# A change to a kernel

A Trainium2 kernel in raw Bass. Each change is traced through the code before it is run; then its result is given, and at the end why.

## The inputs

From the reference program:

~~~python
D_MODEL = 1024
BATCH = 1
SEQ = 1024
DEPTH = 2
DEC_BATCH = 8
DEC_SEQ = 1
PAST_LEN = 4096
PAGE_SIZE = 128
MIX_W = D_MODEL
MLA_V = 128
MLA_W = D_MODEL // 2
MLA_HEADS = MLA_W // MLA_V
MLA_NOPE = 128
MLA_ROPE = 64
MLA_QK = MLA_NOPE + MLA_ROPE
Q_LORA = (3 * D_MODEL) // 8
KV_LORA = D_MODEL // 4
ROPE_THETA = 10000.0
ATTN_SCALE = MLA_QK ** -0.5
Q_BLOCK = 128
RWKV_W = D_MODEL // 4
RWKV_HEAD = 64
RWKV_HEADS = RWKV_W // RWKV_HEAD
DECAY_LORA = 64
ICLR_LORA = 64
SHIFT_W = 3 * RWKV_W + DECAY_LORA + ICLR_LORA
GN_EPS = 64e-5
GM_W = D_MODEL // 4
GM_GROUPS = 4
GM_GROUP_W = GM_W // GM_GROUPS
CHUNK = 128
IN_SPLITS = (Q_LORA, KV_LORA, MLA_ROPE, MLA_W, SHIFT_W, RWKV_W, GM_W, GM_W, GM_W)
IN_W = Q_LORA + KV_LORA + MLA_ROPE + MLA_W + SHIFT_W + RWKV_W + 3 * GM_W
RMS_EPS = 1e-6
kernel_name = "hybrid_mla_rwkv7_gmlp_step"
F32 = jnp.float32
~~~

The reference program's inputs, by name, type and shape:

~~~text
x_prompt: float32 [1, 1024, 1024]
x_sample: float32 [8, 1, 1024]
c_prompt: float32 [1, 1024]
c_sample: float32 [8, 1024]
cache_ckv: float32 [2, 320, 128, 256]
cache_kpe: float32 [2, 320, 128, 64]
page_table: int32 [8, 32]
state_wkv: float32 [2, 8, 4, 64, 64]
state_shift: float32 [2, 8, 896]
w_ada: float32 [2, 1024, 3072]
b_ada: float32 [2, 3072]
norm_pre_g: float32 [2, 1024]
norm_post_g: float32 [2, 1024]
w_in: float32 [2, 1024, 3136]
q_norm_g: float32 [2, 384]
kv_norm_g: float32 [2, 256]
w_uq: float32 [2, 384, 4, 192]
w_uk: float32 [2, 256, 4, 128]
w_uv: float32 [2, 256, 4, 128]
rw_mu: float32 [2, 896]
rw_w0: float32 [2, 256]
rw_w_decay_up: float32 [2, 64, 256]
rw_a0: float32 [2, 256]
rw_w_a_up: float32 [2, 64, 256]
rw_k_k: float32 [2, 256]
rw_k_a: float32 [2, 256]
rw_r_k: float32 [2, 4, 64]
rw_lnx_g: float32 [2, 256]
rw_lnx_b: float32 [2, 256]
gm_ln_g: float32 [2, 256]
gm_ln_b: float32 [2, 256]
gm_w_s: float32 [2, 4, 128, 128]
gm_b_s: float32 [2, 4, 128]
w_out: float32 [2, 1024, 1024]
~~~

## The kernel

This version passes the check below. Parts that the changes do not touch are left out, as marked.

~~~python
from contextlib import ExitStack
import numpy as np
import concourse.bass as bass
from concourse import mybir
F32 = mybir.dt.float32
I32 = mybir.dt.int32
ALU = mybir.AluOpType
ACT = mybir.ActivationFunctionType
AX = mybir.AxisListType
P = 128
D = 1024
KT = D // P
S = 1024
NS = 8
T = S + NS
NT = S // P
DEPTH = 2
H = 4
QL, KVL, RP = 384, 256, 64
QT_, NV_ = QL // P, 68
# ... lines 21 to 25 left out
CH = T // 3
V_BADA, V_PRE, V_POST, V_QN, V_MU, V_W0, V_A0, V_KK, V_KA, V_RK, V_LG, V_LB, V_W00, V_B0 = (
    0, 24, 32, 40, 43, 50, 52, 54, 56, 58, 60, 62, 64, 66)
C_ID, C_NEG, C_HALF, C_ONE, C_SU, C_IU, C_LEV, C_ROPE = 0, 128, 256, 384, 512, 640, 768, 768 + 7 * 128
LEVELS = 7
NCONST = C_ROPE + 9 * 96
# ... lines 32 to 39 left out
def constants():
# ... lines 41 to 52 left out
    half = RP // 2
# ... lines 54 to 62 left out
def bass_hybrid_trunk(nc, a):
    with ExitStack() as ctx:
# ... lines 65 to 67 left out
        def sem(name):
            s = ctx.enter_context(nc.semaphore(name))
            sems.append(s)
            return s
        PB = ctx.enter_context(nc.psum_tensor("PB", [P, 8, 512], F32))
        R0 = sb("R0", [P, 8 * T])
        R1 = sb("R1", [P, 4 * 1032])
        R2 = sb("R2", [P, 10 * T])
        R3 = sb("R3", [P, 15416])
        R4 = sb("R4", [P, 7 * (T + 1)])
        WUQ = sb("WUQ", [P, 2304])
        CST = sb("CST", [P, NCONST])
        cT = sb("cT", [P, KT, 9])
        vec = sb("vec", [P, NV_])
        modT = sb("modT", [P, 24, 9])
# ... lines 83 to 89 left out
        rup = sb("rup", [P, 256])
# ... lines 91 to 99 left out
        ident = CST[:, C_ID:C_ID + P]
        ones = CST[:, C_ONE:C_ONE + P]
        half = CST[:, C_HALF:C_HALF + P]
        rope = CST[:, C_ROPE:].rearrange("p (t c) -> p t c", c=96)
        mixT = R0[:].rearrange("p (k t) -> p k t", t=T)
        hT = R2[:, 0:8 * T].rearrange("p (k t) -> p k t", t=T)
# ... lines 106 to 113 stand in the diff
        kT = R3[:, 6192:6192 + 4096].rearrange("p (h t) -> p h t", t=S)
        vv = R3[:, 10288:10288 + 4096].rearrange("p (t c) -> p t c", c=512)
        wkv_in = R3[:, 6192:6192 + 2560].rearrange("p (k c) -> p k c", c=KVW)
# ... lines 117 to 121 left out
        kpeo = R4[:, 5976:5976 + 9 * P].rearrange("p (t c) -> p t c", c=P)
        uT = R4[:, 0:2 * T].rearrange("p (k t) -> p k t", t=T)
        wuk = R0[:, 4 * T:4 * T + 1024].rearrange("p (k c) -> p k c", c=512)
# ... lines 125 to 150 stand in the diff
            lay = bass.ds(layer, 1)
            def dram(name):
                ap = a[name][lay]
                names = " ".join("abcdef"[:len(ap.shape) - 2])
                return ap.rearrange(f"o p {names} -> (o p) {names}")
# ... lines 156 to 161 stand in the diff
            xn_ready = sem("xn_ready")
# ... lines 163 to 166 left out
            ss = small[:, 0:9]
# ... lines 168 to 194 stand in the diff
                            tr = pe.transpose(PB[:, 1 + n % 4, j * P:(j + 1) * P], xt[:, hf * 4 + j, k * P:(k + 1) * P], ident)
                        tr.then_inc(tr_full, 1)
                    for k in range(KT):
                        tr = pe.transpose(PB[:, 5, k * NS:(k + 1) * NS], xt[0:NS, NT, k * P:(k + 1) * P], ident[0:NS, 0:NS])
                    tr.then_inc(tr_full, 1)
                @block.gpsimd
                def _(pool):
                    pool.wait_ge(ms_ready, 1)
# ... lines 203 to 208 stand in the diff
                    for t in range(9):
# ... lines 210 to 218 stand in the diff
                                             ALU.add, ALU.mult).then_inc(mod_ready, 1)
                    dve.drain()
                    for n in range(16):
                        k, hf = n // 2, n % 2
                        if k % 2 == 1:
                            dve.wait_ge(tr_full, n + 1)
                            dve.tensor_scalar(hT[:, k, hf * 512:(hf + 1) * 512], PB[:, 1 + n % 4, :], sc1[:, k, 0:1],
                                              modT[:, k, 0:1], ALU.mult, ALU.add).then_inc(tr_dve, 1)
                    dve.wait_ge(tr_full, 17)
                    hs = hT[:, :, S:T]
                    dve.tensor_tensor(hs, PB[:, 5, 0:64].rearrange("p (k c) -> p k c", c=NS), sc1[:, :, 1:9], ALU.mult)
                    dve.drain()
# ... lines 231 to 240 stand in the diff
                        if k % 2 == 0:
                            act.wait_ge(tr_full, n + 1)
                            act.activation(hT[:, k, hf * 512:(hf + 1) * 512], PB[:, 1 + n % 4, :], ACT.Identity,
                                           bias=modT[:, k, 0:1], scale=sc1[:, k, 0:1]).then_inc(tr_act, 1)
# ... lines 245 to 250 stand in the diff
            sm_full = sem("sm_full")
# ... lines 252 to 267 left out
            scq, nscq = small[:, 123:131], small[:, 131:139]
# ... lines 269 to 287 left out
            bigbank = lambda n: PB[:, 3 * (bigno[n] % 2):3 * (bigno[n] % 2) + 3, 0:CH]
            smlbank = lambda *n: PB[:, 6 + smlno[n] % 2, :]
# ... lines 290 to 296 stand in the diff
                            if name[:2] == "gv":
                                sp.wait_ge(sm_full, smlno[("gv", 8)] + 1)
# ... lines 299 to 304 stand in the diff
                            sp.dma_start(wuv, dram("w_uv")).then_inc(s_w, 16)
                            sp.dma_start(wukT, dram("w_ukT")).then_inc(s_w, 16)
                            sp.dma_start(wsT[:], dram("gm_ws")).then_inc(s_w, 16)
                            sp.dma_start(rup[:], dram("rw_up")).then_inc(s_w, 16)
                            sp.dma_start(shs[:], dram("state_shift")).then_inc(s_w, 16)
                            sp.dma_start(kvg[:], a["kv_norm_g"][lay].broadcast_to([P, KVL])).then_inc(s_w, 16)
                            sp.dma_start(lng[:], a["gm_ln_g"][lay].broadcast_to([P, 256])).then_inc(s_w, 16)
                            sp.dma_start(lnb[:], a["gm_ln_b"][lay].broadcast_to([P, 256])).then_inc(s_w, 16)
                            for f in range(2):
# ... lines 314 to 319 stand in the diff
                            sp.dma_start(a["ckv"][lay, S:T].rearrange("o p c -> (o p) c"), kvraw[0:NS, NT, 0:KVL]).then_inc(s_out, 16)
# ... lines 321 to 326 stand in the diff
                    sp.wait_ge(s_out, 96)
                @block.tensor
                def _(pe):
# ... lines 330 to 346 left out
                    pe.wait_ge(s_wkv, 16)
# ... lines 348 to 510 left out
                def _(dve):
# ... lines 512 to 550 left out
                    def turned(t):
                        full("qt", t)
                        dve.tensor_copy(qpeT[:, :, cols(t)], smlbank("qt", t)[:, 0:256].rearrange("p (f c) -> p f c", f=2)[:, :, 0:rows(t)]).then_inc(sm_free, 1)
# ... lines 554 to 590 left out
                    for t in range(8):
                        full("z", t)
                        dve.tensor_tensor(zt[:, t % 2], smlbank("z", t)[:, 0:256].rearrange("p (f c) -> p f c", f=2), bsB[:], ALU.add).then_inc(sm_free, 1)
# ... lines 594 to 604 left out
            ex_done = sem("ex_done")
            pr_ready = sem("pr_ready")
            pt_full = sem("pt_full")
            pt_done = sem("pt_done")
            pv_full = sem("pv_full")
            pv_done = sem("pv_done")
            df_done = sem("df_done")
            mx_done = sem("mx_done")
            kr_done = sem("kr_done")
            sq_done = sem("sq_done")
            ru_full = sem("ru_full")
            ra_done = sem("ra_done")
            rd_done = sem("rd_done")
            kk_done = sem("kk_done")
            b_done = sem("b_done")
            rk_done = sem("rk_done")
# ... lines 621 to 628 stand in the diff
            mxr, nbr = small[:, 139:171], small[:, 171:203]
# ... lines 630 to 642 stand in the diff
                    sp.dma_start(dram("shift"), pT[:, :, S:T + 1]).then_inc(s_sh, 16)
                    sp.wait_ge(s_sh, 16)
                @block.tensor
                def _(pe):
                    def scores(n):
# ... lines 648 to 749 stand in the diff
                        act.activation(e0[:, f, :], cmid[:, f, :], ACT.Exp, scale=KAPPA)
                        act.activation(ecol[:, f, 0, :], cmid[:, f, :], ACT.Exp, scale=-KAPPA)
# ... lines 752 to 757 stand in the diff
                    pool.drain()
                    for j in range(7):
                        if j >= 4:
                            pool.wait_ge(mx_done, j - 3)
                        pool.tensor_tensor(X[:, j % 4, 0:S], pT[:, j, 0:S], pT[:, j, 1:S + 1], ALU.subtract)
                        pool.tensor_tensor(X[:, j % 4, S:T], shs[:, j, :], pT[:, j, S + 1:T + 1], ALU.subtract).then_inc(df_done, 1)
                    for f in range(2):
                        pool.wait_ge(kr_done, f + 1)
                        pool.wait_ge(mx_done, 7)
# ... lines 767 to 773 stand in the diff
                    for f in range(2):
                        pool.wait_ge(ea_done, 2 * f + 1)
                        pool.tensor_tensor(A2[:, f, 0:S], A2[:, f, 0:S], X[:, 2 + f, 0:S], ALU.mult)
                    pool.drain()
                @block.vector
                def _(dve):
# ... lines 780 to 787 stand in the diff
                        dve.drain()
                        dve.tensor_tensor(nbr[:, n:n + 1], mxr[:, n:n + 1], nscq[:, i:i + 1], ALU.mult).then_inc(nb_ready, 1)
                    def normalise(n):
                        i = n // H
# ... lines 792 to 799 stand in the diff
                        m = mixT[:, h, i * P:(i + 1) * P]
                        dve.tensor_tensor(m, PB[:, 6, 0:P], m, ALU.mult).then_inc(pv_done, 1)
                    def mix(j):
                        dve.wait_ge(df_done, j + 1)
                        dve.wait_ge(s_sh, 16)
                        dve.scalar_tensor_tensor(q_(j), X[:, j % 4, :], vec[:, V_MU + j:V_MU + j + 1], q_(j), ALU.mult, ALU.add).then_inc(mx_done, 1)
                    def key_gain(f):
# ... lines 807 to 813 stand in the diff
                        dve.reciprocal(x, x)
# ... lines 815 to 862 stand in the diff
                        dve.tensor_tensor(q_(2 + f)[:, 0:S], q_(2 + f)[:, 0:S], X[:, 2 + f, 0:S], ALU.mult)
                        kk3 = A1[:, f, 0:S].rearrange("p (i t) -> p i t", t=P)
# ... lines 865 to 870 stand in the diff
# ... lines 871 to 1542 left out
def layout(i):
# ... lines 1544 to 1549 left out
    rowsk = lambda x: x.reshape(DEPTH, -1, P, x.shape[-1]).transpose(0, 2, 1, 3)
    win = rowsk(f("w_in"))
    uq = f("w_uq")
    return {
        "consts": constants(),
        "x_prompt": f("x_prompt")[0], "x_sample": f("x_sample")[:, 0],
        "cT": np.concatenate([f("c_prompt"), f("c_sample")]).reshape(9, KT, P).transpose(2, 1, 0),
        "page_table": f("page_table").reshape(1, -1),
# ... lines 1558 to 1564 stand in the diff
        "w_uk": rowsk(f("w_uk").reshape(DEPTH, KVL, -1)), "w_uv": rowsk(f("w_uv").reshape(DEPTH, KVL, -1)),
# ... lines 1566 to 1593 left out
~~~

## The check

Each version is built for the chip and then run in the instruction-level simulator with its race detector on. The run must end, and the outputs must be finite and agree with the reference within bounds. A version can fail by a data race, a semaphore race, a deadlock, NaN or inf, wrong values, a read of memory that it has not written, or a refusal by the build. The simulator fills memory that was never written with NaN and refuses most reads of bytes that still belong to an earlier tile.

## Change 1, to the kernel above

~~~diff
--- before.py
+++ after.py
@@ -106,8 +106,7 @@
         xt = R3[:, 0:9 * D].rearrange("p (t d) -> p t d", d=D)
         ring = R1[:, 0:4096].rearrange("p (s k c) -> p s k c", s=4, c=P)
         pT = R4[:].rearrange("p (j t) -> p j t", t=T + 1)
-        ada = ([R0[:, i * 2048:(i + 1) * 2048] for i in range(4)] + [R1[:, 0:2048], R1[:, 2048:4096]]
-               + [R4[:, i * 2048:(i + 1) * 2048] for i in range(3)])
+        ada = [R0[:, 0:3072], R0[:, 3072:6144], R4[:, 0:3072], R4[:, 3072:6144], R1[:, 0:3072]]
         NADA = len(ada)
         qT = R3[:, 0:4 * T].rearrange("p (h t) -> p h t", t=T)
         qpeT = R3[:, 4128:4128 + 2 * T].rearrange("p (f t) -> p f t", t=T)
@@ -125,26 +124,22 @@
         wuv = R0[:, 5 * T:5 * T + 1024].rearrange("p (k c) -> p k c", c=512)
         wuq = WUQ[:].rearrange("p (k c) -> p k c", c=768)
         vraw = WUQ[:].rearrange("p (t c) -> p t c", c=256)
+        s_c = sem("s_c")
         s_init = sem("s_init")
-        s_y0 = sem("s_y0")
         with nc.Block() as block:
             @block.sync
             def _(sp):
-                sp.dma_start(CST[:], a["consts"]).then_inc(s_init, 16)
+                sp.dma_start(cT[:], a["cT"]).then_inc(s_c, 16)
                 sp.dma_start(xt[:, 0:NT, :], a["x_prompt"].rearrange("(t p) d -> p t d", p=P)).then_inc(s_init, 16)
                 sp.dma_start(xt[0:NS, NT, :], a["x_sample"]).then_inc(s_init, 16)
-                sp.dma_start(cT[:], a["cT"]).then_inc(s_init, 16)
-                sp.dma_start(a["x_stream"][0, 0:S], a["x_prompt"]).then_inc(s_y0, 16)
-                sp.dma_start(a["x_stream"][0, S:T], a["x_sample"]).then_inc(s_y0, 16)
-                sp.wait_ge(s_init, 64)
-                sp.wait_ge(s_y0, 32)
+                sp.dma_start(CST[:], a["consts"]).then_inc(s_init, 16)
             @block.vector
             def _(dve):
                 dve.memset(small[:, 0:27], 1.0)
                 dve.memset(small[:, 27:60], -0.5)
             @block.scalar
             def _(act):
-                act.wait_ge(s_init, 64)
+                act.wait_ge(s_c, 16)
                 act.activation(cT[:], cT[:], ACT.Silu)
         sems.clear()
         with nc.Fori(0, DEPTH) as layer:
@@ -156,6 +151,9 @@
             s_vec = sem("s_vec")
             ada_in = [sem(f"ada_in{i}") for i in range(NADA)]
             ada_used = sem("ada_used")
+            cp_ready = sem("cp_ready")
+            am_done = sem("am_done")
+            mt_full = sem("mt_full")
             ss_done = sem("ss_done")
             rx_ready = sem("rx_ready")
             ms_ready = sem("ms_ready")
@@ -168,27 +166,37 @@
             ms = small[:, 9:18]
             rx = small[:, 18:27]
             mhalf = small[:, 27:60]
+            cP = WUQ[:, 0:256].rearrange("p (k m) -> p k m", m=32)
+            am = WUQ[:, 256:1280].rearrange("p (r c) -> p r c", r=2)
             with nc.Block() as block:
                 @block.sync
                 def _(sp):
                     sp.dma_start(vec[:], dram("vecs")).then_inc(s_vec, 16)
-                    for c in range(12):
-                        if c >= NADA:
-                            sp.wait_ge(ada_used, c - NADA + 1)
-                        sp.dma_start(ada[c % NADA], dram("w_ada").rearrange("p (c n) -> p c n", c=12)[:, c, :]).then_inc(ada_in[c % NADA], 16)
+                    for k in range(KT):
+                        if k >= NADA:
+                            sp.wait_ge(ada_used, k - NADA + 1)
+                        sp.dma_start(ada[k % NADA], dram("w_ada")[:, k, :]).then_inc(ada_in[k % NADA], 16)
                 @block.tensor
                 def _(pe):
-                    for c in range(12):
-                        w = ada[c % NADA].rearrange("p (k n) -> p k n", k=KT)
-                        pe.wait_ge(ada_in[c % NADA], 16 * (c // NADA + 1))
-                        for m in range(2):
-                            for k in range(KT):
-                                mm = pe.matmul(PB[:, 0, (2 * c + m) * 9:(2 * c + m + 1) * 9],
-                                               w[:, k, m * P:(m + 1) * P], cT[:, k, :], start=(k == 0), stop=(k == KT - 1))
+                    pe.wait_ge(cp_ready, 1)
+                    for k in range(KT):
+                        pe.wait_ge(ada_in[k % NADA], 16 * (k // NADA + 1))
+                        for n in range(6):
+                            o = 32 * (n % 4)
+                            mm = pe.matmul(PB[o:o + 32, 6 * (n // 4), :], cP[:, k, :], ada[k % NADA][:, n * 512:(n + 1) * 512],
+                                           start=(k == 0), stop=(k == KT - 1), skip_group_check=True)
                         mm.then_inc(ada_used, 1)
+                    pe.wait_ge(s_init, 48)
                     pe.wait_ge(xn_ready, 9)
                     for n in range(16):
                         k, hf = n // 2, n % 2
+                        if n == 4:
+                            pe.wait_ge(am_done, 1)
+                            for j in range(4):
+                                pe.transpose(PB[:, 0, j * P:(j + 1) * P], am[:, 0, j * P:(j + 1) * P], ident)
+                            for j in range(4):
+                                mt = pe.transpose(PB[:, 6, j * P:j * P + 64], am[0:64, 1, j * P:(j + 1) * P], ident[0:64, 0:64])
+                            mt.then_inc(mt_full, 1)
                         if n >= 4:
                             pe.wait_ge(tr_act if (n // 2) % 2 == 0 else tr_dve, 2 * ((n - 4) // 4) + n % 2 + 1)
                         for j in range(4):
@@ -203,6 +211,9 @@
                     pool.tensor_tensor(rx, ms, mhalf[:, 0:9], ALU.pow).then_inc(rx_ready, 1)
                 @block.vector
                 def _(dve):
+                    dve.memset(cP, 0.0)
+                    dve.drain()
+                    dve.tensor_copy(cP[:, :, 0:9], cT[:]).then_inc(cp_ready, 1)
                     dve.wait_ge(ss_done, 1)
                     dve.tensor_scalar(ms, ss, 1.0 / D, 1e-6, ALU.mult, ALU.add).then_inc(ms_ready, 1)
                     dve.wait_ge(rx_ready, 1)
@@ -210,9 +221,12 @@
                         n = P if t < NT else NS
                         dve.tensor_scalar(xt[0:n, t, :], xt[0:n, t, :], rx[0:n, t:t + 1], None, ALU.mult).then_inc(xn_ready, 1)
                     dve.wait_ge(s_vec, 16)
-                    dve.wait_ge(ada_used, 12)
-                    dve.tensor_tensor(modT[:], PB[:, 0, 0:216].rearrange("p (m c) -> p m c", c=9),
-                                      vec[:, 0:24].unsqueeze(2).broadcast_to([P, 24, 9]), ALU.add)
+                    dve.wait_ge(mt_full, 1)
+                    for r in range(2):
+                        m = (4, 2)[r]
+                        dve.tensor_tensor(modT[:, 16 * r:16 * r + 4 * m, :].rearrange("p (c j) x -> p c j x", j=4),
+                                          PB[:, 6 * r, :].rearrange("p (j c x) -> p c j x", j=4, c=4)[:, 0:m, :, 0:9],
+                                          vec[:, 16 * r:16 * r + 4 * m].rearrange("p (c j) -> p c j", j=4).unsqueeze(3).broadcast_to([P, m, 4, 9]), ALU.add)
                     dve.drain()
                     dve.scalar_tensor_tensor(sc1[:], modT[:, 8:16, :], 1.0,
                                              vec[:, V_PRE:V_PRE + 8].unsqueeze(2).broadcast_to([P, 8, 9]),
@@ -231,10 +245,14 @@
                     dve.tensor_tensor(hs, hs, modT[:, 0:8, 1:9], ALU.add)
                 @block.scalar
                 def _(act):
+                    act.wait_ge(s_init, 48)
                     for t in range(9):
                         n = P if t < NT else NS
                         sq = act.activation(R2[0:n, t * D:(t + 1) * D], xt[0:n, t, :], ACT.Square, accum_out=ss[0:n, t:t + 1])
                     sq.then_inc(ss_done, 1)
+                    act.wait_ge(ada_used, KT)
+                    act.activation(am[:, 0, :], PB[:, 0, :], ACT.Identity)
+                    act.activation(am[0:64, 1, :], PB[0:64, 6, :], ACT.Identity).then_inc(am_done, 1)
                     act.wait_ge(mod_ready, 1)
                     for n in range(16):
                         k, hf = n // 2, n % 2
@@ -245,6 +263,7 @@
             s_w = sem("s_w")
             s_wkv = sem("s_wkv")
             s_wuq = sem("s_wuq")
+            s_x0 = sem("s_x0")
             win_in = [sem(f"win_in{i}") for i in range(4)]
             big_full = sem("big_full")
             big_free = sem("big_free")
@@ -290,7 +309,6 @@
             with nc.Block() as block:
                 @block.sync
                 def _(sp):
-                    sp.dma_start(wkv_in, dram("w_kv").rearrange("p (k c) -> p k c", k=KT)).then_inc(s_wkv, 16)
                     for i in range(len(BLOCKS)):
                         if i >= 4:
                             name = BLOCKS[i - 4][0]
@@ -299,6 +317,8 @@
                             else:
                                 sp.wait_ge(big_full, bigno[name] + 1)
                         sp.dma_start(ring[:, i % 4], dram("w_in")[:, i]).then_inc(win_in[i % 4], 16)
+                        if i == 1:
+                            sp.dma_start(wkv_in, dram("w_kv").rearrange("p (k c) -> p k c", k=KT)).then_inc(s_wkv, 16)
                         if i == 2:
                             sp.dma_start(wuq, dram("w_uq")).then_inc(s_wuq, 16)
                             sp.dma_start(wuk, dram("w_uk")).then_inc(s_w, 16)
@@ -314,6 +334,9 @@
                                 for g in range(2):
                                     sp.dma_start(bsB[g * 64:(g + 1) * 64, f, :],
                                                  a["gm_b_s"][lay, 2 * f + g].broadcast_to([64, P])).then_inc(s_w, 16)
+                        if i == 4:
+                            sp.dma_start(a["x_stream"][0, 0:S], a["x_prompt"]).then_inc(s_x0, 16)
+                            sp.dma_start(a["x_stream"][0, S:T], a["x_sample"]).then_inc(s_x0, 16)
                         if i == 10:
                             sp.wait_ge(ckv_fin, 9)
                             sp.dma_start(a["ckv"][lay, 0:S].rearrange("o (t p) c -> p (o t) c", p=P), kvraw[:, 0:NT, 0:KVL]).then_inc(s_out, 16)
@@ -321,6 +344,7 @@
                             sp.wait_ge(kpe_fin, 1)
                             sp.dma_start(a["kpe"][lay, 0:S].rearrange("o (t p) c -> p (o t) c", p=P), kpeo[:, 0:NT, 0:RP]).then_inc(s_out, 16)
                             sp.dma_start(a["kpe"][lay, S:T].rearrange("o p c -> (o p) c"), kpeo[0:NS, NT, 0:RP]).then_inc(s_out, 16)
+                    sp.wait_ge(s_x0, 32)
                     sp.wait_ge(vn_done, 1)
                     sp.dma_start(dram("vchunk_p"), vraw[:, 7, :]).then_inc(s_out, 16)
                     sp.dma_start(dram("vchunk_s"), vraw[0:NS, 8, :]).then_inc(s_out, 16)
@@ -621,8 +645,8 @@
             cm_done = sem("cm_done")
             ea_done = sem("ea_done")
             NI = NT * H
-            prob = R2[:, 4 * T:4 * T + 2048].rearrange("p (s c) -> p s c", s=2)
-            probT = R2[:, 4 * T + 2048:4 * T + 3072].rearrange("p (j c) -> p j c", c=P)
+            prob = R2[:, 4 * T:4 * T + 2048]
+            probT = R2[:, 4 * T + 2048:4 * T + 4096].rearrange("p (s j c) -> p s j c", s=2, c=P)
             A1, A2, A3 = (R2[:, o:o + 2 * T].rearrange("p (f t) -> p f t", f=2) for o in (0, 2 * T, 8 * T))
             X = R1[:, 0:4 * T].rearrange("p (i t) -> p i t", t=T)
             q_ = lambda j: pT[:, j, 1:T + 1]
@@ -630,13 +654,23 @@
             Lr, rL = sm2[:, 0:32], sm2[:, 32:64]
             cmid, cend = (sm2[:, o:o + 16].rearrange("p (f i) -> p f i", f=2) for o in (64, 80))
             e0, decs = (sm2[:, o:o + 16].rearrange("p (f i) -> p f i", f=2) for o in (96, 112))
+            NSM = 4 * H
+            back = lambda n: n - 4 if n < NSM else (NSM - 3, NSM - 1)[n - NSM] if n < NSM + 2 else n - 2
+            issued = lambda n: [m for m in range(NI) if max(0, back(m) + 1) == n]
+            s0 = lambda n: (n % 4) * 512 if n < NSM else (n % 2) * 1024
+            sbank = lambda n: PB[:, 0:4, :].rearrange("p b c -> p (b c)")[:, s0(n):s0(n) + (n // H + 1) * P]
+            pbuf = lambda n: prob[:, s0(n):s0(n) + (n // H + 1) * P]
+            tbank = lambda n, j: 4 + n % 2 if n < NSM else 4 + j // 4
             ptc = lambda n: sum(1 if m // H < 4 else 2 for m in range(n))
             chunk = lambda c: slice(c * CH, (c + 1) * CH)
             UN = [("ss", f, c) for f in range(2) for c in range(3)] \
                 + [(w, f, c) for w in ("w", "a") for f in range(2) for c in range(3)] \
                 + [("bo", f, c) for f in range(2) for c in range(3)]
             uno = {u: i for i, u in enumerate(UN)}
-            N_SS, N_Z, N_BO = 11, 14, 23
+            N_SS, N_Z, N_BO, N_E = 11, 14, 22, 28
+            units_of = lambda n: ([2 * (n - N_SS), 2 * (n - N_SS) + 1] if N_SS <= n < N_SS + 3 else
+                                  [6 + 2 * (n - N_Z), 7 + 2 * (n - N_Z)] if N_Z <= n < N_Z + 6 else
+                                  [18 + n - N_BO] if N_BO <= n < N_BO + 6 else [])
             with nc.Block() as block:
                 @block.sync
                 def _(sp):
@@ -648,102 +682,80 @@
                         i, h = n // H, n % H
                         r, f = (h % 2) * 64, h // 2
                         W = (i + 1) * P
-                        if n >= 2:
-                            pe.wait_ge(ex_done, n - 1)
+                        if back(n) >= 0:
+                            pe.wait_ge(ex_done, back(n) + 1)
                         for c in range(0, W, 512):
                             w = min(512, W - c)
-                            to = PB[:, 2 * (n % 2) + c // 512, 0:w]
+                            to = sbank(n)[:, c:c + w]
                             pe.matmul(to, qT[:, h, i * P:(i + 1) * P], kT[:, h, c:c + w], start=True, stop=False)
                             mm = pe.matmul(to, qpeT[r:r + 64, f, i * P:(i + 1) * P], kpeT[r:r + 64, c:c + w], start=False, stop=True)
                         mm.then_inc(sc_full, 1)
+                    def turn(n):
+                        i = n // H
+                        if n >= NSM:
+                            pe.wait_ge(pt_done, ptc(n))
+                        elif n >= 2:
+                            pe.wait_ge(pt_done, ptc(n - 1))
+                        pe.wait_ge(pr_ready, n + 1)
+                        for j in range(i + 1):
+                            tr = pe.transpose(PB[:, tbank(n, j), (j % 4) * P:(j % 4 + 1) * P], pbuf(n)[:, j * P:(j + 1) * P], ident)
+                            if j == i or j == 3:
+                                tr.then_inc(pt_full, 1)
                     def outputs(n):
                         i, h = n // H, n % H
-                        pe.wait_ge(pr_ready, n + 1)
-                        for j in range(i + 1):
-                            tr = pe.transpose(PB[:, 4 + j // 4, (j % 4) * P:(j % 4 + 1) * P], prob[:, n % 2, j * P:(j + 1) * P], ident)
-                            if j == i or j == 3:
-                                tr.then_inc(pt_full, 1)
-                        pe.wait_ge(pt_done, ptc(n + 1))
                         if n >= 1:
                             pe.wait_ge(pv_done, n)
+                        pe.wait_ge(pt_done, ptc(n + 1))
                         for j in range(i + 1):
-                            mm = pe.matmul(PB[:, 6, 0:P], vv[:, j, h * P:(h + 1) * P], probT[:, j, :], start=(j == 0), stop=(j == i))
+                            mm = pe.matmul(PB[:, 6, 0:P], vv[:, j, h * P:(h + 1) * P], probT[:, n % 2, j, :], start=(j == 0), stop=(j == i))
                         mm.then_inc(pv_full, 1)
                     def unit(w, f, c):
                         u = uno[(w, f, c)]
+                        if u:
+                            pe.wait_ge(rd_done, u)
                         if w == "bo":
-                            if u > 18:
-                                pe.wait_ge(rd_done, u - 18)
-                            else:
-                                pe.wait_ge(ra_done, 19)
                             if c == 0:
                                 pe.wait_ge(rk_done, f + 1)
                             lhsT, rhs = half, X[:, 2 + f, chunk(c)]
+                        elif w == "ss":
+                            if c == 0:
+                                pe.wait_ge(sq_done, f + 1)
+                            lhsT, rhs = half, X[:, 2 + f, chunk(c)]
                         else:
-                            if u:
-                                pe.wait_ge(ra_done, u + (u >= 6))
-                            if w == "ss":
-                                pe.wait_ge(sq_done, f + 1)
-                                lhsT, rhs = half, X[:, 2 + f, chunk(c)]
-                            else:
-                                r = 0 if w == "w" else 64
-                                lhsT, rhs = rup[r:r + 64, f * P:(f + 1) * P], q_(6)[r:r + 64, chunk(c)]
+                            if u == 6:
+                                pe.wait_ge(ra_done, 2)
+                            r = 0 if w == "w" else 64
+                            lhsT, rhs = rup[r:r + 64, f * P:(f + 1) * P], q_(6)[r:r + 64, chunk(c)]
                         pe.matmul(PB[:, 7, 0:CH], lhsT, rhs, start=True, stop=True).then_inc(ru_full, 1)
-                    scores(0)
                     for n in range(NI):
-                        if n + 1 < NI:
-                            scores(n + 1)
-                        outputs(n)
-                        if N_SS <= n < N_SS + 3:
-                            for c in range(2):
-                                u = 2 * (n - N_SS) + c
-                                unit(*UN[u])
-                        if N_Z <= n < N_Z + 6:
-                            for c in range(2):
-                                unit(*UN[6 + 2 * (n - N_Z) + c])
-                        if N_BO <= n < N_BO + 6:
-                            unit(*UN[18 + n - N_BO])
+                        for m in issued(n):
+                            scores(m)
+                        turn(n)
+                        if n >= 1:
+                            outputs(n - 1)
+                        for u in units_of(n):
+                            unit(*UN[u])
+                    outputs(NI - 1)
                 @block.scalar
                 def _(act):
                     def exps(n):
                         i = n // H
                         act.wait_ge(nb_ready, n + 1)
-                        src = PB[:, 2 * (n % 2):2 * (n % 2) + 2, :].rearrange("p b c -> p (b c)")[:, 0:(i + 1) * P]
-                        act.activation(prob[:, n % 2, 0:(i + 1) * P], src, ACT.Exp, bias=nbr[:, n:n + 1], scale=scq[:, i:i + 1],
+                        if back(n) >= 0:
+                            act.wait_ge(pt_full, ptc(back(n) + 1))
+                        act.activation(pbuf(n), sbank(n), ACT.Exp, bias=nbr[:, n:n + 1], scale=scq[:, i:i + 1],
                                        accum_out=Lr[:, n:n + 1]).then_inc(ex_done, 1)
                     def turned(n):
                         i = n // H
+                        if n >= 2:
+                            act.wait_ge(pv_full, n - 1)
                         for j in range(0, i + 1, 4):
                             act.wait_ge(pt_full, ptc(n) + j // 4 + 1)
                             w = min(4, i + 1 - j)
-                            act.activation(probT[:, j:j + w, :], PB[:, 4 + j // 4, 0:w * P].rearrange("p (j c) -> p j c", c=P),
+                            act.activation(probT[:, n % 2, j:j + w, :], PB[:, tbank(n, j), 0:w * P].rearrange("p (j c) -> p j c", c=P),
                                            ACT.Identity).then_inc(pt_done, 1)
-                    def unit(w, f, c):
-                        u = uno[(w, f, c)]
-                        act.wait_ge(ru_full, u + 1)
-                        src = PB[:, 7, 0:CH]
-                        if w == "ss":
-                            act.activation(A3[:, f, chunk(c)], src, ACT.Sqrt).then_inc(ra_done, 1)
-                        elif w == "w":
-                            act.activation(X[:, f, chunk(c)], src, ACT.Sigmoid, bias=vec[:, V_W0 + f:V_W0 + f + 1]).then_inc(ra_done, 1)
-                        else:
-                            act.activation(A2[:, f, chunk(c)], src, ACT.Sigmoid, bias=vec[:, V_A0 + f:V_A0 + f + 1]).then_inc(ra_done, 1)
-                    exps(0)
-                    for n in range(NI):
-                        if n + 1 < NI:
-                            exps(n + 1)
-                        turned(n)
-                        if N_SS <= n < N_SS + 3:
-                            for c in range(2):
-                                unit(*UN[2 * (n - N_SS) + c])
-                            if n == N_SS + 2:
-                                act.wait_ge(mx_done, 7)
-                                act.activation(q_(6)[0:64, :], q_(6)[0:64, :], ACT.Tanh).then_inc(ra_done, 1)
-                        if N_Z <= n < N_Z + 6:
-                            for c in range(2):
-                                unit(*UN[6 + 2 * (n - N_Z) + c])
-                    act.wait_ge(rd_done, 6)
-                    for f in range(2):
+                    def chunk_factors(f):
+                        act.wait_ge(rd_done, 24)
                         act.wait_ge(cm_done, f + 1)
                         act.activation(X[:, 2 + f, 0:S], X[:, f, 0:S], ACT.Exp, scale=KAPPA).then_inc(ea_done, 1)
                         act.activation(decs[:, f, :], X[:, f, S:T], ACT.Exp, scale=-KAPPA)
@@ -752,6 +764,25 @@
                         act.activation(ecol[:, f, 1, :], cend[:, f, :], ACT.Exp, scale=-KAPPA)
                         act.drain()
                         act.activation(X[:, f, 0:S], X[:, f, 0:S], ACT.Exp, scale=-KAPPA).then_inc(ea_done, 1)
+                    for m in issued(0):
+                        exps(m)
+                    for n in range(NI):
+                        turned(n)
+                        if n >= 1:
+                            for m in issued(n):
+                                exps(m)
+                        if n == N_SS + 2:
+                            act.wait_ge(rd_done, 6)
+                            act.activation(A3, A3, ACT.Sqrt).then_inc(ra_done, 1)
+                            act.wait_ge(mx_done, 7)
+                            act.activation(q_(6)[0:64, :], q_(6)[0:64, :], ACT.Tanh).then_inc(ra_done, 1)
+                        if n == N_Z + 5:
+                            act.wait_ge(rd_done, 18)
+                            for z, v in ((X, V_W0), (A2, V_A0)):
+                                for f in range(2):
+                                    act.activation(z[:, f, :], z[:, f, :], ACT.Sigmoid, bias=vec[:, v + f:v + f + 1]).then_inc(ra_done, 1)
+                        if N_E <= n < N_E + 2:
+                            chunk_factors(n - N_E)
                 @block.gpsimd
                 def _(pool):
                     pool.memset(pT[:, :, 0:1], 0.0)
@@ -767,7 +798,7 @@
                         pool.tensor_tensor(X[:, 2 + f, :], A1[:, f, :], A1[:, f, :], ALU.mult).then_inc(sq_done, 1)
                     for f in range(2):
                         pool.wait_ge(kk_done, 6)
-                        pool.wait_ge(ra_done, 19)
+                        pool.wait_ge(ra_done, 6)
                         pool.wait_ge(rk_done, 2)
                         pool.tensor_tensor(A2[:, f, :], A2[:, f, :], A1[:, f, :], ALU.mult).then_inc(b_done, 1)
                     pool.drain()
@@ -780,8 +811,8 @@
                     def maxima(n):
                         i = n // H
                         dve.wait_ge(sc_full, n + 1)
-                        src = PB[:, 2 * (n % 2):2 * (n % 2) + 2, :].rearrange("p b c -> p (b c)")[:, 0:(i + 1) * P]
-                        diag = PB[:, 2 * (n % 2) + i // 4, (i % 4) * P:(i % 4 + 1) * P]
+                        src = sbank(n)
+                        diag = src[:, i * P:(i + 1) * P]
                         dve.tensor_tensor(diag, diag, CST[:, C_NEG:C_NEG + P], ALU.add)
                         dve.drain()
                         dve.tensor_reduce(mxr[:, n:n + 1], src, AX.X, ALU.max)
@@ -792,8 +823,7 @@
                         dve.wait_ge(ex_done, n + 1)
                         dve.reciprocal(rL[:, n:n + 1], Lr[:, n:n + 1])
                         dve.drain()
-                        p = prob[:, n % 2, 0:(i + 1) * P]
-                        dve.tensor_scalar(p, p, rL[:, n:n + 1], None, ALU.mult).then_inc(pr_ready, 1)
+                        dve.tensor_scalar(pbuf(n), pbuf(n), rL[:, n:n + 1], None, ALU.mult).then_inc(pr_ready, 1)
                     def gated(n):
                         i, h = n // H, n % H
                         dve.wait_ge(pv_full, n + 1)
@@ -807,7 +837,7 @@
                         dve.drain()
                         dve.tensor_scalar(A1[:, f, :], q_(2 + f), vec[:, V_KK + f:V_KK + f + 1], None, ALU.mult).then_inc(kr_done, 1)
                     def unit_key(f, c):
-                        dve.wait_ge(ra_done, uno[("ss", f, c)] + 1)
+                        dve.wait_ge(ra_done, 1)
                         x = A3[:, f, chunk(c)]
                         dve.tensor_scalar(x, x, 1e-12, None, ALU.max)
                         dve.drain()
@@ -815,48 +845,21 @@
                         dve.drain()
                         dve.tensor_tensor(A1[:, f, chunk(c)], A1[:, f, chunk(c)], x, ALU.mult).then_inc(kk_done, 1)
                     def key_rate(f):
-                        dve.wait_ge(ra_done, 16 + 3 * f)
+                        dve.wait_ge(ra_done, 5 + f)
                         x = X[:, 2 + f, :]
                         dve.tensor_scalar(x, A2[:, f, :], -1.0, vec[:, V_KA + f:V_KA + f + 1], ALU.add, ALU.mult)
                         dve.drain()
                         dve.scalar_tensor_tensor(q_(2 + f), x, 1.0, q_(2 + f), ALU.add, ALU.mult)
                         dve.drain()
                         dve.scalar_tensor_tensor(x, q_(f), vec[:, V_RK + f:V_RK + f + 1], q_(2 + f), ALU.mult, ALU.mult).then_inc(rk_done, 1)
-                    def bonus(f, c):
-                        dve.wait_ge(ru_full, uno[("bo", f, c)] + 1)
-                        dve.tensor_tensor(A3[:, f, chunk(c)], PB[:, 7, 0:CH], q_(4 + f)[:, chunk(c)], ALU.mult).then_inc(rd_done, 1)
-                    def log_decay(f):
-                        x = X[:, f, 0:S].rearrange("p (i t) -> p i t", t=P)
-                        dve.wait_ge(ra_done, 10 + 3 * f)
-                        for i in range(NT):
-                            dve.tensor_tensor_scan(x[:, i, :], ones, x[:, i, :], 0.0, ALU.mult, ALU.add)
-                        dve.drain()
-                        dve.tensor_copy(cmid[:, f, :].unsqueeze(2), x[:, :, 63:64])
-                        dve.drain()
-                        dve.tensor_tensor(cend[:, f, :].unsqueeze(2), x[:, :, 127:128], cmid[:, f, :].unsqueeze(2), ALU.subtract)
-                        dve.drain()
-                        dve.tensor_tensor(x, x, cmid[:, f, :].unsqueeze(2).broadcast_to([P, NT, P]), ALU.subtract).then_inc(cm_done, 1)
-                    maxima(0)
-                    for n in range(NI):
-                        if n < 7:
-                            mix(n)
-                        if n in (7, 8):
-                            key_gain(n - 7)
-                        if N_SS + 1 <= n < N_SS + 7:
-                            unit_key((n - N_SS - 1) // 3, (n - N_SS - 1) % 3)
-                        if n in (N_Z + 7, N_Z + 8):
-                            key_rate(n - N_Z - 7)
-                        if n in (N_Z + 9, N_Z + 10):
-                            log_decay(n - N_Z - 9)
-                        normalise(n)
-                        if n >= 1:
-                            gated(n - 1)
-                        if N_BO + 2 <= n < N_BO + 8:
-                            bonus((n - N_BO - 2) // 3, (n - N_BO - 2) % 3)
-                        if n + 1 < NI:
-                            maxima(n + 1)
-                    gated(NI - 1)
-                    for f in range(2):
+                    def unit(w, f, c):
+                        dve.wait_ge(ru_full, uno[(w, f, c)] + 1)
+                        if w == "bo":
+                            dve.tensor_tensor(A3[:, f, chunk(c)], PB[:, 7, 0:CH], q_(4 + f)[:, chunk(c)], ALU.mult).then_inc(rd_done, 1)
+                        else:
+                            to = {"ss": A3, "w": X, "a": A2}[w]
+                            dve.tensor_copy(to[:, f, chunk(c)], PB[:, 7, 0:CH]).then_inc(rd_done, 1)
+                    def factored(f):
                         dve.wait_ge(ea_done, 2 * f + 2)
                         dve.wait_ge(b_done, 2)
                         dve.tensor_tensor(q_(f)[:, 0:S], q_(f)[:, 0:S], X[:, f, 0:S], ALU.mult)
@@ -865,6 +868,46 @@
                         e3 = X[:, f, 0:S].rearrange("p (i t) -> p i t", t=P)
                         dve.tensor_tensor(kk3[:, :, 1:P], kk3[:, :, 1:P], e3[:, :, 0:P - 1], ALU.mult)
                         dve.tensor_tensor(kk3[:, :, 0:1], kk3[:, :, 0:1], e0[:, f, :].unsqueeze(2), ALU.mult)
+                    def log_decay(f):
+                        x = X[:, f, 0:S].rearrange("p (i t) -> p i t", t=P)
+                        dve.wait_ge(ra_done, 3 + f)
+                        for i in range(NT):
+                            dve.tensor_tensor_scan(x[:, i, :], ones, x[:, i, :], 0.0, ALU.mult, ALU.add)
+                        dve.drain()
+                        dve.tensor_copy(cmid[:, f, :].unsqueeze(2), x[:, :, 63:64])
+                        dve.drain()
+                        dve.tensor_tensor(cend[:, f, :].unsqueeze(2), x[:, :, 127:128], cmid[:, f, :].unsqueeze(2), ALU.subtract)
+                        dve.drain()
+                        dve.tensor_tensor(x, x, cmid[:, f, :].unsqueeze(2).broadcast_to([P, NT, P]), ALU.subtract).then_inc(cm_done, 1)
+                    for m in issued(0):
+                        maxima(m)
+                    for m in issued(0):
+                        normalise(m)
+                    for n in range(NI):
+                        if n >= 2:
+                            gated(n - 2)
+                        if n >= 1:
+                            for m in issued(n):
+                                maxima(m)
+                        if n < 7:
+                            mix(n)
+                        if n in (7, 8):
+                            key_gain(n - 7)
+                        if N_SS + 3 <= n < N_SS + 9:
+                            unit_key((n - N_SS - 3) // 3, (n - N_SS - 3) % 3)
+                        if n in (N_Z + 6, N_Z + 7):
+                            key_rate(n - N_Z - 6)
+                        if n in (N_Z + 8, N_Z + 9):
+                            log_decay(n - N_Z - 8)
+                        if N_E + 1 <= n < N_E + 3:
+                            factored(n - N_E - 1)
+                        if n >= 1:
+                            for m in issued(n):
+                                normalise(m)
+                        for u in units_of(n):
+                            unit(*UN[u])
+                    gated(NI - 2)
+                    gated(NI - 1)
             s_tab = sem("s_tab")
             pg_in = [sem(f"pg_in{g}") for g in range(PAGES // 2)]
             kn_in = sem("kn_in")
@@ -1558,7 +1601,7 @@
         "cache": np.concatenate([f("cache_ckv"), f("cache_kpe")], axis=3),
         "gsum": (np.arange(P)[:, None] % 32 == np.arange(P)[None, :] % 32).astype(np.float32),
         "vecs": np.concatenate([feat(v) for v in vecs], axis=2),
-        "w_ada": rowsk(f("w_ada")).reshape(DEPTH, P, KT, 12, 256).transpose(0, 1, 3, 2, 4).reshape(DEPTH, P, -1),
+        "w_ada": rowsk(f("w_ada")),
         "w_kv": win[..., KVC0:KVC0 + KVW].reshape(DEPTH, P, -1),
         "w_in": np.stack([win[..., c:c + w] for _, c, w in BLOCKS], axis=2),
         "w_uq": rowsk(np.concatenate([uq[..., :128].reshape(DEPTH, QL, -1), uq[..., 128:].reshape(DEPTH, QL, -1)], axis=2)),
~~~

### Trace

1. Hunks in order.
- `ada`: nine 2048-column slots become five 3072-column slots in R0, R4, R1.
- Init block: new `s_c`; `s_y0` and the final waits go; order is cT, xt, xt tail, CST.
- Semaphores `cp_ready`, `am_done`, `mt_full`; `cP` and `am` in WUQ.
- w_ada by k-tile; matmuls into PB banks 0 and 6; transposes back at n == 4.
- DVE builds cP, then modT from banks 0 and 6. ACT evacuates to `am`.
- Projection block: `s_x0`, wkv moved after i == 1, x_stream copies at i == 4.
- Attention block: new score ring, `probT` doubled, units evacuated by DVE, `units_of`, `chunk_factors`, `factored`.
- Host `w_ada` layout.

2. Does `ada` fit? R0 is 8*1032 = 8256 columns; slots end at 6144. R4 is 7*1033 = 7231; 6144 fits. R1 is 4128; 3072 fits. `dram("w_ada")[:, k, :]` is [128, 3072], matching rowsk (DEPTH, P, 8, 3072). Slots for k = 5, 6, 7 reuse 0, 1, 2 after `ada_used` 1, 2, 3. The PE wait `16*(k//5+1)` is 32 for k = 5. That closes.

3. Init block. `s_init` reaches 48 from three DMAs on one semaphore, and every wait is for the full 48, so partial counts cannot mislead. `sems.clear()` follows the first block, so the loop's clearing does not include the names made before it: `s_c`, `s_init`. In trip 1 of `Fori`, `s_init` is still 48 and the wait passes. But who loads xt in layer 1? Layer 0's end is in left-out lines. That stays unseen.

4. Do init DMAs in flight cross the Block end? ACT waits `s_c` before Silu. xt is read by ACT after `act.wait_ge(s_init, 48)`. CST is read by PE ident after `pe.wait_ge(s_init, 48)`. DVE reads xt in the scale loop after `rx_ready`, which follows `ms_ready`, which follows `ss_done` from ACT. Pool reads `ms`, ordered by `ms_ready`, and `mhalf`, written by a memset in the earlier block. DVE's later reads of CST lie in later blocks. PE's first matmul reads `cP`, not CST. Closed. Whether a Block's end drains DMAs is not needed here.

5. `cP`: memset, drain, copy `cT` [P, 8, 9] into [:, :, 0:9]; Silu was written in the earlier block by ACT. The old PE read cT across the same block boundary with no semaphore, so the Block joins engines. WUQ 0:256 and 256:1280 fit 2304. Of WUQ's other uses, `wuq` and `vraw` come in the next block, from i == 2 on. At layer 1, vraw's out DMA was awaited by `s_out`, 96. Count: ckv two, kpe two, vchunk two, so 96. Fine.

6. Modulation matmuls. lhsT [128, 32], rhs [128, 512], output partitions o..o+32, o = 0, 32, 64, 96, bank 0 for n = 0..3, bank 6 for n = 4, 5. Start partition selects the column tile, legal at 96. Groups in different quadrants are independent on zero regions, each quadrant-bank has one group. With start on k = 0 only, accumulation holds. `skip_group_check` covers interleaving. All column tiles share one row tile, so no row-tile collision arises.

7. ACT evacuates after `ada_used` 8: bank 0 all partitions, bank 6 partitions 0:64, both written. `am[0:64, 1]` likewise. Then `am_done` increments on the second activation; does the first complete before it? ACT is strict FIFO and both are on ACT, so completion order follows, and PE's wait covers both. PE's transposes write banks 0 and 6 after `am_done`, so after the reads.

8. Order on PE: at n == 4 it waits for `am_done`. ACT needs ada_used, already incremented by PE. ACT first does Squares after s_init. PE needs `xn_ready` 9 before n = 0: DVE supplies after rx. Transposes n = 0..3 go to banks 1..4. DVE then waits `mt_full`, PE gives it at n == 4 before waiting tr_act. No cycle. Bank 5 holds sample rows. Squares write R2[0:9*1024] = 9216 of 10320; hT writes follow `mod_ready`. Fine.

9. Transposed layout: bank 0 column j*128 + 32c + x is feature block j of chunk c, i.e. m index 4c + j. The view `(j c x)` with c=4 gives x = 32; permuted [:, j, c, x] must appear as c, j, x: `"p (j c x) -> p c j x"`, then [:, 0:m, :, 0:9]. modT view is (c j) x with j = 4. r = 0: m = 4, modT 0:16. r = 1: 16:24, m = 2; bank 6 columns j*128..j*128+64 written, c = 0, 1. Good. One PSUM input. vec broadcast matches [P, m, 4, 9].

10. mt_full orders bank 0 transposes through in-order matmul completion. `am[0:64, 1, ...]` with K = 64 and ident 64x64 is legal. Are bank 0 reads by DVE concurrent with PE's tr writes? Those use banks 1..5. Closed.

11. R0/R1/R4 slots: mod block's R1 is overwritten by `ring` in the next block; joined. R4 in the next block: `qd`, `kvraw`, `kpeo`, `uT` and `pT`. Fine. In layer 1, `ada` DMAs write R0, R1, R4 at block start, as before.

12. wkv moves behind i == 1. `wkv_in` sits in R3 6192..8752, and PE waits `s_wkv`. Ring issue i = 0, 1 has no wait, so no cycle. x_stream at i == 4: issued every layer. Layer 1 would overwrite x_stream[0] with the inputs again, same bytes; index [0] was used in the old init. Is it read in layer 1 of the same block? Readers are left out; `sp.wait_ge(s_x0, 32)` finishes within the block, and the old readers lay after init. If the layer's tail reads x_stream[lay], the wait closes it. The i == 4 path first waits `big_full` or the small one, so nothing new blocks.

13. Attention ring. NSM = 16. back(n): n<16 is n-4; back(16) = 13, back(17) = 15, back(18) = 16, so n-2. issued: m at max(0, back+1): n = 0: m = 0..3; n = 1: 4; ... n = 12: 15; n = 14: 16; n = 16: 17; n = 17: 18; ... n = 30: 31. n = 13 and 15: none. Slots: m<16, W ≤ 512, bank m%4. m = 16: banks 0,1, W = 640; prior users 12 and 13; back 13 covers both. m = 17: banks 2,3; users 14, 15. Good.

14. PE `scores(m)` waits ex_done back+1: for m = 4 at n = 1, ex_done 1. DVE also reads and writes the bank before exp; ex follows through nb_ready. ex order on ACT is in m order, good. ACT `exps(m)` writes pbuf once transposes of back(m) are done: `pt_full` ptc(back+1). PE turn(back) precedes. prob also read/written by DVE normalise, finished before `pr_ready`. DVE normalise in place after ex_done. Good.

15. turn(n): banks n<16: 4 + n%2; waits pt_done ptc(n-1), bank user n-2 evacuated. n ≥ 16: both banks, waits ptc(n). n = 16 waits all through 15. n = 17 waits ptc(17). ACT turned(n) waits pv_full n-1 (probT slot n-2 used). PE trip n: scores, turn(n), outputs(n-1), units. ACT turned(n) needs turn(n) and outputs(n-2), both earlier. outputs(n-1) waits pv_done n-1, from DVE gated(n-2) at DVE trip n, before other waits. pt_done ptc(n) by turned(n-1). Fine.

16. DVE trip n: gated(n-2), maxima(issued n), ..., normalise. PE turn(n) needs pr_ready n+1. For n = 14: issued m = 16; turn(14) needs normalise(14), issued at trip 11. turn(16) needs normalise(16) at trip 14. turn(17): m = 17 issued at trip 16. For n = 18: m = 18 issued at 17. ACT exps(m) in trip n after turned(n), while PE turn(n) needs only earlier m. maxima(m) in DVE trip n waits scores at PE trip n, needing ex_done back+1 = n, exps of ACT trip earlier. normalise waits exps in ACT trip n, after turned(n), after PE turn(n): fine.

17. Units. PE at trip n ends with units; DVE at trip n ends with evacuations; unit u waits rd_done u. Unit ss f at N_SS = 11 needs sq_done 1, from Pool after kr_done (trip 7, 8) and mx_done 7. Pool writes X[:, 2+f] for f = 0, 1 after mx 7 (j = 6 uses X[2]); done. ss reads chunks; `c == 0` wait covers later chunks.

18. ACT trip 13: waits rd_done 6, produced by DVE trip 13 end, PE trip 13 end. DVE normalise at trip 13: issued empty. But PE units at trip 13 come after turn(13), outputs(12): needs turned(12), fine. Sqrt in place gives ra 1; Tanh ra 2. Unit 6 at PE trip 14 waits ra_done 2, after scores(16), turn(14). ACT trip 13 does not await PE trip 14. Good. DVE unit_key at trips 14..19 waits ra 1.

19. The a units evacuate into A2 = R2[2T..4T], w into X 0,1. prob starts at 4T and probT ends 4T+4096 = 8T - 32, A3 from 8T: 4096 ≤ 4128. Disjoint. But X[:, 0:2] overwritten by w units at trip 14+: mix reads done at trip 6, with DVE drains in between. A2 earlier use: Pool none. Sigmoid at ACT trip 19 waits rd_done 18 (units 6..17 at trips 14..19). Index ra: 3, 4 for X f 0, 1; 5, 6 for A2. log_decay 3+f, key_rate 5+f, match. `activation(A3, A3)` covers [P, 2, T], all chunks CH = 344 * 3 = 1032.

20. key_rate at DVE trips 20, 21 writes X[2+f]; its previous readers, the ss matmuls, finished by rd 6. rk_done 1 at trip 20, 2 at trip 21. bo f = 0 at trips 22..24, f = 1 at 25..27. Pool b: kk_done 6 (trip 19), ra 6, rk 2: A2 read by key_rate finished. Good. DVE A3 for bo overwrites unit_key's reads, trips 14..19 before 22, with DVE drains in between, as in key_rate.

21. log_decay at trips 22, 23, cm_done 1, 2. chunk_factors at ACT trips 28, 29 waits rd 24 (trip 27), cm f+1. It writes X[2+f], last read by bo. PE bo finished. Pool then multiplies A2 by X[2+f] after ea 2f+1. `factored(f)` at DVE trips 29, 30 waits ea_done 2f+2 and b_done 2, and reads X[:, f], writes q_(f), q_(2+f), A1. A1 was read by Pool before b_done 2. q_(2+f) times X[2+f]: ea ordering fine. ACT trip 29 chunk_factors(1) awaits nothing from DVE trip 29's factored.

22. Does ACT trip 28 chunk stall a cycle? DVE trip 29 factored(0) precedes normalise(30), whose exps sits in ACT trip 29 before chunk_factors(1). DVE trip 30 factored(1) waits ACT trip 29. No cycle.

23. Same-engine hazards. In factored the new neighbours are key_rate and normalise, long before. `e0` is written by ACT before `act.drain()` and the second ea. `gated(n-2)` modifies mixT, PB bank 6; PE outputs(n-1) waits pv_done. decs, ecol are ACT writes read after the block. ACT's Sqrt in place and Sigmoid in place read DVE data after rd_done. log_decay's scan on X waits ra. unit_key drains inside. maxima(m) writes diag, drains, then reduces; four at the start are consecutive on distinct banks. DVE unit `tensor_copy` reads bank 7 only. ACT bank 0..3 reads against PE/DVE on other banks: maxima for m touches its own bank(s). At m = 16, banks 0, 1 are freed by ex 14.

24. DVE mixT in gated for m: R0 mixT; wuk/wuv are earlier. pv_done counts in order.

25. Weighing: every new wait has an earlier producer, and modT layout agrees. The riskiest new access is `exps` rewriting a prob slot, closed by `act.wait_ge(pt_full, ptc(back(n) + 1))`; next is loading x_stream every layer, whose reader is unseen. The forecast is a pass.

Verdict before the run: it passes the check (chance of passing: 75 in 100).

### Result

The version passed the check.

## Why change 1 passed

A near version deadlocked:

~~~text
DeadlockException: Deadlock detected!
simulate(): machine quiescent with 30 timeline(s) still parked — deadlock:
  core 0 I-2506: parked on SemWait { wait: SyncWait { sync_type: semaphore, id: 160, ant_name: Some("rd_done"), wait_mode: sem_ge_imm, wait_value: Some(1), wait_reg: None }, receive_overhead_ns: 29 }
  core 0 I-2896: parked on SemWait { wait: SyncWait { sync_type: semaphore, id: 150, ant_name: Some("pt_full"), wait_mode: sem_ge_imm, wait_value: Some(35), wait_reg: None }, receive_overhead_ns: 8 }
[cut]
~~~

From that version to this one (the hunks that bear on the fault; 5 others are left out):

~~~diff
--- before.py
+++ after.py
@@ -668,5 +668,8 @@
                 + [("bo", f, c) for f in range(2) for c in range(3)]
             uno = {u: i for i, u in enumerate(UN)}
-            N_SS, N_Z, N_BO = 11, 14, 23
+            N_SS, N_Z, N_BO, N_E = 11, 14, 22, 28
+            units_of = lambda n: ([2 * (n - N_SS), 2 * (n - N_SS) + 1] if N_SS <= n < N_SS + 3 else
+                                  [6 + 2 * (n - N_Z), 7 + 2 * (n - N_Z)] if N_Z <= n < N_Z + 6 else
+                                  [18 + n - N_BO] if N_BO <= n < N_BO + 6 else [])
             with nc.Block() as block:
                 @block.sync
@@ -709,21 +712,19 @@
                     def unit(w, f, c):
                         u = uno[(w, f, c)]
+                        if u:
+                            pe.wait_ge(rd_done, u)
                         if w == "bo":
-                            if u > 18:
-                                pe.wait_ge(rd_done, u - 18)
-                            else:
-                                pe.wait_ge(ra_done, 19)
                             if c == 0:
                                 pe.wait_ge(rk_done, f + 1)
                             lhsT, rhs = half, X[:, 2 + f, chunk(c)]
+                        elif w == "ss":
+                            if c == 0:
+                                pe.wait_ge(sq_done, f + 1)
+                            lhsT, rhs = half, X[:, 2 + f, chunk(c)]
                         else:
-                            if u:
-                                pe.wait_ge(ra_done, u + (u >= 6))
-                            if w == "ss":
-                                pe.wait_ge(sq_done, f + 1)
-                                lhsT, rhs = half, X[:, 2 + f, chunk(c)]
-                            else:
-                                r = 0 if w == "w" else 64
-                                lhsT, rhs = rup[r:r + 64, f * P:(f + 1) * P], q_(6)[r:r + 64, chunk(c)]
+                            if u == 6:
+                                pe.wait_ge(ra_done, 2)
+                            r = 0 if w == "w" else 64
+                            lhsT, rhs = rup[r:r + 64, f * P:(f + 1) * P], q_(6)[r:r + 64, chunk(c)]
                         pe.matmul(PB[:, 7, 0:CH], lhsT, rhs, start=True, stop=True).then_inc(ru_full, 1)
                     for n in range(NI):
@@ -733,13 +734,6 @@
                         if n >= 1:
                             outputs(n - 1)
-                        if N_SS <= n < N_SS + 3:
-                            for c in range(2):
-                                u = 2 * (n - N_SS) + c
-                                unit(*UN[u])
-                        if N_Z <= n < N_Z + 6:
-                            for c in range(2):
-                                unit(*UN[6 + 2 * (n - N_Z) + c])
-                        if N_BO <= n < N_BO + 6:
-                            unit(*UN[18 + n - N_BO])
+                        for u in units_of(n):
+                            unit(*UN[u])
                     outputs(NI - 1)
                 @block.scalar
@@ -866,10 +853,23 @@
                         dve.drain()
                         dve.scalar_tensor_tensor(x, q_(f), vec[:, V_RK + f:V_RK + f + 1], q_(2 + f), ALU.mult, ALU.mult).then_inc(rk_done, 1)
-                    def bonus(f, c):
-                        dve.wait_ge(ru_full, uno[("bo", f, c)] + 1)
-                        dve.tensor_tensor(A3[:, f, chunk(c)], PB[:, 7, 0:CH], q_(4 + f)[:, chunk(c)], ALU.mult).then_inc(rd_done, 1)
+                    def unit(w, f, c):
+                        dve.wait_ge(ru_full, uno[(w, f, c)] + 1)
+                        if w == "bo":
+                            dve.tensor_tensor(A3[:, f, chunk(c)], PB[:, 7, 0:CH], q_(4 + f)[:, chunk(c)], ALU.mult).then_inc(rd_done, 1)
+                        else:
+                            to = {"ss": A3, "w": X, "a": A2}[w]
+                            dve.tensor_copy(to[:, f, chunk(c)], PB[:, 7, 0:CH]).then_inc(rd_done, 1)
+                    def factored(f):
+                        dve.wait_ge(ea_done, 2 * f + 2)
+                        dve.wait_ge(b_done, 2)
+                        dve.tensor_tensor(q_(f)[:, 0:S], q_(f)[:, 0:S], X[:, f, 0:S], ALU.mult)
+                        dve.tensor_tensor(q_(2 + f)[:, 0:S], q_(2 + f)[:, 0:S], X[:, 2 + f, 0:S], ALU.mult)
+                        kk3 = A1[:, f, 0:S].rearrange("p (i t) -> p i t", t=P)
+                        e3 = X[:, f, 0:S].rearrange("p (i t) -> p i t", t=P)
+                        dve.tensor_tensor(kk3[:, :, 1:P], kk3[:, :, 1:P], e3[:, :, 0:P - 1], ALU.mult)
+                        dve.tensor_tensor(kk3[:, :, 0:1], kk3[:, :, 0:1], e0[:, f, :].unsqueeze(2), ALU.mult)
                     def log_decay(f):
                         x = X[:, f, 0:S].rearrange("p (i t) -> p i t", t=P)
-                        dve.wait_ge(ra_done, 10 + 3 * f)
+                        dve.wait_ge(ra_done, 3 + f)
                         for i in range(NT):
                             dve.tensor_tensor_scan(x[:, i, :], ones, x[:, i, :], 0.0, ALU.mult, ALU.add)
@@ -894,26 +894,19 @@
                         if n in (7, 8):
                             key_gain(n - 7)
-                        if N_SS + 1 <= n < N_SS + 7:
-                            unit_key((n - N_SS - 1) // 3, (n - N_SS - 1) % 3)
-                        if n in (N_Z + 7, N_Z + 8):
-                            key_rate(n - N_Z - 7)
-                        if n in (N_Z + 9, N_Z + 10):
-                            log_decay(n - N_Z - 9)
+                        if N_SS + 3 <= n < N_SS + 9:
+                            unit_key((n - N_SS - 3) // 3, (n - N_SS - 3) % 3)
+                        if n in (N_Z + 6, N_Z + 7):
+                            key_rate(n - N_Z - 6)
+                        if n in (N_Z + 8, N_Z + 9):
+                            log_decay(n - N_Z - 8)
+                        if N_E + 1 <= n < N_E + 3:
+                            factored(n - N_E - 1)
                         if n >= 1:
                             for m in issued(n):
                                 normalise(m)
-                        if N_BO + 2 <= n < N_BO + 8:
-                            bonus((n - N_BO - 2) // 3, (n - N_BO - 2) % 3)
+                        for u in units_of(n):
+                            unit(*UN[u])
                     gated(NI - 2)
                     gated(NI - 1)
-                    for f in range(2):
-                        dve.wait_ge(ea_done, 2 * f + 2)
-                        dve.wait_ge(b_done, 2)
-                        dve.tensor_tensor(q_(f)[:, 0:S], q_(f)[:, 0:S], X[:, f, 0:S], ALU.mult)
-                        dve.tensor_tensor(q_(2 + f)[:, 0:S], q_(2 + f)[:, 0:S], X[:, 2 + f, 0:S], ALU.mult)
-                        kk3 = A1[:, f, 0:S].rearrange("p (i t) -> p i t", t=P)
-                        e3 = X[:, f, 0:S].rearrange("p (i t) -> p i t", t=P)
-                        dve.tensor_tensor(kk3[:, :, 1:P], kk3[:, :, 1:P], e3[:, :, 0:P - 1], ALU.mult)
-                        dve.tensor_tensor(kk3[:, :, 0:1], kk3[:, :, 0:1], e0[:, f, :].unsqueeze(2), ALU.mult)
             s_tab = sem("s_tab")
             pg_in = [sem(f"pg_in{g}") for g in range(PAGES // 2)]
~~~

The rule comes from the code: each queue runs in order, so a wait must be met by something that does not sit behind that wait.

The easiest break is the traffic through PSUM bank 7. In the near version PE issued `unit("bo", 0, 1)` at the end of trip 24 and waited there for `rd_done` 1. DVE raised it in `bonus(0, 0)`, at the end of trip 25. Before that, DVE trip 25 runs `maxima(26)`, which needs `scores(26)`, and PE issues those at the start of trip 25, behind its own wait.

The message fits: one instruction parked on `rd_done` at 1, another on `pt_full` at 35. `ptc(25)` is 34, so 35 is the first half of `turn(25)`, which ACT's `turned(25)` awaits. DVE's own wait is cut, so `maxima(26)` is the likely third party.

In the passing version PE and DVE both end trip n with `for u in units_of(n):`, and DVE's `unit` evacuates every kind of unit. DVE trip n needs from PE only scores issued at the start of trip n, earlier outputs, those units and, through ACT's trip n, `turn(n)`, which PE issues before the units. PE's `pe.wait_ge(rd_done, u)` for the first unit of a trip is met by an earlier DVE trip, and for a second one by the evacuation just before it.

On a chip. No chip run of this version is shown, and a pass in the simulator leaves that open.

The trace in hindsight. Step 17 decided it, with the scores order of step 16: "PE at trip n ends with units; DVE at trip n ends with evacuations". Step 25 nevertheless ranked `exps` rewriting a prob slot as the riskiest access, not this handshake.

Step 23 is false: "key_rate and normalise, long before". `key_rate` is at trips 20 and 21, but `normalise(30)` and `normalise(31)` directly follow `factored` in trips 29 and 30, and `maxima` directly precedes it. They touch other bytes, so nothing follows. The same step says `gated(n-2)` modifies PB bank 6; the code only reads that bank and writes `mixT`, and nothing follows from that either.

Steps 3 and 12 rested on left-out lines, for the reload of `xt` and the readers of `x_stream`. The pass settles both for the simulator.

To carry over. When a bank's evacuation moves between in-order queues in a software-pipelined loop, check for each trip that the consumer reaches the evacuation without needing anything the producer issues after its wait for it.
